# A change to a kernel

A Trainium2 kernel in raw Bass. Each change is traced through the code before it is run; then its result is given, and at the end why.

## The inputs

From the reference program:

~~~python
D_MODEL = 1024
BATCH = 1
SEQ = 256
DEPTH = 2
GRID_W = 64
CTX_LEN = 256
D_MIX = 1024
HEAD_DIM = 64
EPS = 1e-6
A_GROUPS = 4
A_WIDTH = A_GROUPS * HEAD_DIM
CHUNK = 128
B_HEADS = 8
B_KV_HEADS = 2
B_GROUP = B_HEADS // B_KV_HEADS
B_WIDTH = B_HEADS * HEAD_DIM
B_KV_WIDTH = B_KV_HEADS * HEAD_DIM
Q_BLOCK = 128
ATTN_SCALE = HEAD_DIM ** -0.5
ROPE_THETA = 10000.0
HALF_ROT = HEAD_DIM // 2
ROPE_FREQS = HALF_ROT // 2
C_HEADS = 4
C_WIDTH = C_HEADS * HEAD_DIM
M_CHUNK = 128
F_BIAS_LO = 3.0
F_BIAS_HI = 6.0
SPLIT_SIZES = (A_WIDTH, A_WIDTH, A_WIDTH,
               B_WIDTH, B_KV_WIDTH, B_KV_WIDTH, B_WIDTH,
               C_WIDTH, C_WIDTH, C_WIDTH, C_WIDTH, C_WIDTH, 4 * C_HEADS)
D_IN = 3 * A_WIDTH + 2 * B_WIDTH + 2 * B_KV_WIDTH + 5 * C_WIDTH + 4 * C_HEADS
N_MIXERS = 4
N_HEADS = D_MODEL // HEAD_DIM
RMS_EPS = 1e-6
NEG_INF = -1e30
ATTN_QBLOCK = 128
MOBA_BLOCK = 256
MOBA_TOPK = 3
MOBA_QCHUNK = 32
MLA_HEADS = N_HEADS
MLA_Q_LORA = 3 * D_MODEL // 8
def setup_inputs(seed=0):
    out = dict(first_inputs(seed))
    for name, value in second_inputs(seed + 1).items():
        if name != "x":
            out[name + "_2"] = value
    return out
def setup_inputs(seed=0):
    import zlib
    import numpy as np
    out = dict(_drawn_inputs(seed))
    spreads = {}
    factors = {'b_ada': 4.994,
     'g_norm': 6.622,
     'b_s': 8.0,
     'g_q': 8.0,
     'g_k': 8.0,
     'g_head': 8.0,
     'norm_mix_2': 5.507,
     'norm_final_2': 2.846,
     'b_q_norm_2': 8.0,
     'b_kv_norm_2': 8.0,
     'ffn_conv_b_2': 3.706}
    for name, (base, spread) in spreads.items():
        noise = np.random.default_rng([zlib.crc32(name.encode()), seed]).standard_normal(out[name].shape)
        drawn = base * np.exp(spread * noise) if base else spread * noise
        out[name] = jnp.asarray(drawn.astype(out[name].dtype))
    for name, factor in factors.items():
        out[name] = (out[name] * factor).astype(out[name].dtype)
    return out
~~~

## The kernel

This version passes the check below. Parts that the changes do not touch are left out, as marked.

~~~python
from contextlib import ExitStack
import numpy as np
import concourse.bass as bass
from concourse import mybir
F32 = mybir.dt.float32
F32R = mybir.dt.float32r
ALU = mybir.AluOpType
ACT = mybir.ActivationFunctionType
AXX = mybir.AxisListType.X
P = 128
D = 1024
KD = D // P
# ... lines 13 to 31 left out
    at = 0
# ... lines 33 to 41 left out
    at = 0
# ... lines 43 to 92 left out
def ffn_order():
    order = [("gate", 0), ("up", 0)]
    for c in range(NF):
        if c + 1 < NF:
            order += [("gate", c + 1), ("up", c + 1)]
        order.append(("down", c))
    return order
IN_BLOCK = {"au": 0, "av": 1, "az": 2, "bq0": 3, "bq1": 4, "bkv": 5, "bz0": 6, "bz1": 7, "cq": 8, "ck": 9, "cv": 10,
            "co": 11, "cz": 12}
IN_NAMES = ("head0", "head1", "ck", "bq0", "bq1", "cq", "au", "av", "az", "bz0", "bz1", "cz", "co")
# ... lines 103 to 106 left out
UQ_BLOCKS = tuple(sum(len(job) for job in names) for names in UQ_JOBS)
# ... lines 108 to 119 left out
    def raises(self, key, by=1):
        sem = self.sem(key[0])
        self.value[key[0]] += by
        assert key not in self.reached, key
        self.reached[key] = self.value[key[0]]
        return sem, by
    def when(self, key):
        return self.sem(key[0]), 1 if self.known is None else self.known[key]
    def due(self, eng, *keys):
        points = []
        for key in keys:
            while not isinstance(key, list) and key in self.alias:
                key = self.alias[key]
            if isinstance(key, list):
                points += self.due(eng, *key)
            elif key is not None:
                sem, value = self.when(key)
                who = (str(eng.engine), key[0])
                if self.seen.get(who, 0) < value:
                    self.seen[who] = value
                    points.append((sem, value))
        return points
class Use:
    def __init__(self, mem, name, n, fill, free, before):
        self.mem, self.empty = mem, before
        kind = name.rstrip("0123456789")
        self.full = (f"{kind}_filled_by_{fill}", name, n)
        self.read = {who: (f"{kind}_read_by_{who}", name, n) for who in free}
        self.freed = list(self.read.values())
class Buffer:
    def __init__(self, name, mem):
        self.name, self.mem, self.n, self.before = name, mem, 0, []
    def take(self, fill, free):
        u = Use(self.mem, self.name, self.n, fill, free, self.before)
        self.n += 1
        self.before = u.freed
        return u
class Ring:
    def __init__(self, name, mems):
        self.buffers, self.n = [Buffer(f"{name}{i}", m) for i, m in enumerate(mems)], 0
    def take(self, fill, free=("dve",)):
        self.n += 1
        return self.buffers[(self.n - 1) % len(self.buffers)].take(fill, free)
# ... lines 163 to 170 left out
def program(nc, known, stream, first, con, gate_b, b_s, w_s, last_gain, out):
    with ExitStack() as ctx:
        sg = Signals(nc, ctx, known)
        raises, when, due, alias = sg.raises, sg.when, sg.due, sg.alias
# ... lines 175 to 224 left out
        def proj(i, n=1):
            return PROJ[:, i * T:(i + n) * T].rearrange("p (a b) -> p a b", b=T)
# ... lines 227 to 234 left out
        QB, KB, CQ, CK, AU, AZ, BZ, CZ, CO = 0, 4, 5, 7, 9, 11, 13, 17, 19
        twin = [ctx.enter_context(nc.psum_tensor(f"bank{2 * i}", [P, 2, 512], F32)) for i in range(4)]
        banks = Ring("bank", [twin[i // 2][:, i % 2] for i in range(8)]).buffers
# ... lines 238 to 241 left out
        GBANK = ring_of(banks[0:4])
        ABANK = ring_of(banks[4:8])
        BESIDE = ring_of(banks[2:8])
        PBANK, ORBANK = ring_of(banks[0:2]), ring_of(banks[6:8])
        SPARE = Ring("spare", [PROJ[:, 6144 + 512 * i:6656 + 512 * i] for i in range(4)])
        PAIR_SCORES = ([ring_of(banks[2:3]), ring_of(banks[3:4])], [ring_of(banks[2::-2]), ring_of(banks[3::-2])])
        PAIR_TURNED = [ring_of(banks[4:5]), ring_of(banks[5:6])]
        OPAIR = ring_of(banks[6:8])
        tile = Ring("tile", TILE)
        small, large = ring_of(tile.buffers[0:5]), ring_of(tile.buffers[5:8])
# ... lines 252 to 255 left out
        def take(n, split=True, at=None):
            got = []
            for j in range(n):
                c = Chunk()
                c.i = len(chunks)
                if at is None:
                    r = len(in_ring) % RAW
                    c.raw = raw[r]
                    c.loaded = (f"raw{r}_loaded", c.i)
                    c.before = in_ring[-RAW] if len(in_ring) >= RAW else None
                    in_ring.append(c)
                else:
                    c.raw = at[j]
                    c.loaded = (f"borrowed{c.i}_loaded", c.i)
                    c.before = None
                c.used = None
                c.n = CHUNK
                c.split = split
                if split:
                    c.s = len(split_list)
                    c.w = (whi[c.s % SPLIT], wlo[c.s % SPLIT])
                    c.hi = [("weight_hi_made", c.s, h) for h in range(2)]
                    c.lo = [("weight_lo_made", c.s, h) for h in range(2)]
                    split_list.append(c)
                chunks.append(c)
                got.append(c)
            return got
# ... lines 283 to 312 left out
        def keep_clock(e, bank, n, *after):
            for point in due(e, ("ones_set",), *after):
                e.wait_ge(*point)
            for _ in range(n):
# ... lines 317 to 327 left out
        class AdaPair:
# ... lines 329 to 332 left out
            def take(self, ring, copied_by="dve"):
                self.row, self.turned = ring.take("pe", (copied_by,)), ring.take("pe", ("dve",))
# ... lines 335 to 348 left out
            def turn(self, e):
                for point in due(e, self.row.freed, self.turned.empty, ("x0_loaded", 0)):
                    e.wait_ge(*point)
                for j, src in enumerate((2, 3, 0, 1) if self.i < 4 else range(4)):
                    mm = nc.tensor.transpose(self.turned.mem[:, P * j:P * (j + 1)], self.room[:, P * src:P * (src + 1)],
                                             ident)
                mm.then_inc(*raises(self.turned.full))
# ... lines 356 to 384 left out
        class AdaBeside:
# ... lines 386 to 393 left out
            def pe_step(self, e, n):
                if n % 2 == 0 and n > 0:
                    self.pairs[n // 2 - 1].turn(e)
# ... lines 397 to 407 left out
        def start(pairs):
            s = stage("start")
            sq = [tile.take("act", ("pe",) if k % 2 else ("dve",)) for k in range(KD)]
            spare_banks = ring_of(banks[4:7])
# ... lines 412 to 415 left out
            tmp = [others.take("dve", ("act", "dve")) for _ in range(KD)]
# ... lines 417 to 424 left out
            def pe(e):
# ... lines 426 to 435 left out
                pairs[0].turn(e)
# ... lines 437 to 443 left out
                pairs[1].turn(e)
# ... lines 445 to 450 left out
                pairs[2].turn(e)
# ... lines 452 to 459 left out
                pairs[3].turn(e)
# ... lines 461 to 562 left out
        class HalvesNorm:
            def __init__(self, l, wo, gain_ready):
# ... lines 565 to 568 left out
                self.tot = [ABANK.take("pe", ("act",)) for _ in range(2)]
                self.ri = tile.take("act", ("dve",))
                others = ring_of([b for b in tile.buffers if b.mem is not self.ri.mem])
                self.tmp = [others.take("dve", ("act", "dve")) for _ in range(KD)]
# ... lines 573 to 596 left out
            def pool(self, e):
                first = self.sq[0]
                for q in self.sq[1:KD - 2]:
                    for point in due(e, first.full, q.full):
                        e.wait_ge(*point)
                    nc.gpsimd.tensor_tensor(first.mem[:], first.mem[:], q.mem[:], ALU.add).then_inc(*raises(q.read["pool"]))
                    e.wait_ge(*when(q.read["pool"]))
# ... lines 604 to 676 left out
        class SquareSum:
            def __init__(self, name, src, nk, reader=("act",)):
                self.name, self.src, self.nk = name, src, nk
                self.sq = [tile.take("act", ("pe",)) for _ in range(nk)]
# ... lines 681 to 697 left out
        class PairedSquares:
            def __init__(self, name, reader=("act",)):
                self.name = name
                self.sq = [tile.take("act", ("pool",)) for _ in range(KD // 2)]
# ... lines 702 to 719 left out
            def pool(self, e):
                first = self.sq[0]
                for q in self.sq[1:]:
                    for point in due(e, first.full, q.full):
                        e.wait_ge(*point)
                    nc.gpsimd.tensor_tensor(first.mem[:], first.mem[:], q.mem[:], ALU.add).then_inc(
                        *raises(q.read["pool"]))
                    e.wait_ge(*when(q.read["pool"]))
                nc.gpsimd.tensor_tensor(first.mem[:, 0:SEQ], first.mem[:, 0:SEQ], first.mem[:, SEQ:2 * SEQ],
                                        ALU.add).then_inc(*raises(("halves_added", self.name)))
# ... lines 730 to 743 left out
        def scaled_operand(name, src, nk, gain, ready, op_free, lo, dst=0, summed=None, gain_ready=None, given_by=None):
# ... lines 745 to 799 left out
        class Job:
            def __init__(self, parts, who, evict, turn=None):
                self.parts, self.who, self.evict, self.turn = parts, who, evict, turn
# ... lines 803 to 805 left out
        def product(name, jobs, op_block, bank=None):
# ... lines 807 to 818 left out
            mine = [c for j in heads for c in j.head] + [c for j in jobs for c, *_ in j.parts if c is not None]
            first = mine[0]
            def fill_bank(e, j):
# ... lines 822 to 833 left out
                if j.turn is not None:
                    t, rows, width = j.turn
# ... lines 836 to 860 left out
            def split_next(e, who, j):
                if j.frees_head:
                    split_ahead(e, who, j.head[1].s + 1 + SPLIT)
                for c, *_ in j.parts:
# ... lines 865 to 900 left out
        def fm_jobs(c, n, who, evict, first_token=0, order=range(KD)):
# ... lines 902 to 908 left out
        def tm_parts(c, lo, n, tts, at=0, first_token=0):
# ... lines 910 to 915 left out
        def copy_out(who, ins_out, ins_in, func=ACT.Copy, scale=1.0):
# ... lines 917 to 919 left out
        def projections(l, op_block, chunks_in):
# ... lines 921 to 923 left out
            def to(at, who, func=ACT.Copy, tokens=n):
                def evict(e, u, t, view):
                    dst = proj(at, 2)[:, :, 0:tokens] if t is None else proj(at + t)[:, 0, :]
# ... lines 927 to 934 left out
            keys = Job([(None, lambda m: m[:], KD, lambda k: (head(k, 0, P), op(k, 0, T)))], "dve",
                       lambda e, u: nc.vector.tensor_copy(proj(KB)[:, 0, :], u.mem[:]).then_inc(*raises(u.read["dve"])))
# ... lines 937 to 948 left out
            ck = fm_jobs(cs["ck"], T, "act", to(CK, "act", tokens=T))
            cq = fm_jobs(cs["cq"], n, "act", to(CQ, "act"))
            au = fm_jobs(cs["au"], n, "act", to(AU, "act", ACT.Gelu_apprx_tanh))
# ... lines 952 to 957 left out
            cz = fm_jobs(cs["cz"], n, "act", to(CZ, "act", ACT.Silu))
            co = fm_jobs(cs["co"], n, "act", to(CO, "act", ACT.Sigmoid))
            first_jobs = cv + [keys]
            for j, bank in zip(first_jobs, (*banks[0:4], banks[7])):
                j.ring = ring_of([bank])
            if l:
                co[0].ring = ring_of([Buffer("bank9", None)])
            p = product(f"proj{l}", first_jobs + ck + q + cq + au + av + az + bz + cz + co, op_block, PBANK)
# ... lines 966 to 968 left out
            for name, jobs in (("q", q), ("ck", ck), ("cv", cv), ("cq", cq), ("au", au), ("av", av), ("az", az),
                               ("bz", bz), ("cz", cz), ("co", co)):
                s.jobs.update({f"{name}_{i}": j for i, j in enumerate(jobs)})
            s.ready = lambda *names: [k for x in names for i in range(8) if f"{x}_{i}" in s.jobs
                                      for k in s.jobs[f"{x}_{i}"].u.freed]
# ... lines 974 to 977 left out
            def given(name):
                j, st = s.jobs[name], stage(f"proj{l}_{name}")
# ... lines 980 to 982 left out
            def emptied(name):
                j, st = s.jobs[name], stage(f"proj{l}_{name}_out")
# ... lines 985 to 995 left out
            def filled_together(names, nm):
                jobs, st = [s.jobs[name] for name in names], stage(f"proj{l}_together")
# ... lines 998 to 1009 left out
            def filled(name):
                stage(f"proj{l}_{name}_in").pe = lambda e: p.fill_bank(e, s.jobs[name])
            def moved(name, bank):
                u, v = s.jobs[name].u, bank.take("pe", (s.jobs[name].who,))
                u.mem, u.empty = v.mem, v.empty
                v.freed[:] = u.freed
            s.given, s.emptied, s.give_gates, s.filled, s.moved = given, emptied, give_gates, filled, moved
            return s
        class HeadNorms:
# ... lines 1019 to 1025 left out
            def square(self, b):
                l, (at, m, g, ready), st = self.l, self.blocks[b], stage(f"qk{self.l}_square")
                t = self.t[b] = small.take("act", ("dve",))
                def act(e):
                    for point in due(e, ready, t.empty):
                        e.wait_ge(*point)
                    nc.scalar.activation(t.mem[:, 0:m], proj(at)[:, 0, 0:m], ACT.Square).then_inc(*raises(t.full))
                st.act = act
            def scale(self, b):
# ... lines 1035 to 1051 left out
                def dve(e):
                    for point in due(e, ("head_factor", l, b)):
                        e.wait_ge(*point)
                    x = proj(at)[:, 0, 0:m]
# ... lines 1056 to 1058 left out
            def rotate_keys(self):
                l, st, t = self.l, stage(f"k{self.l}_rotate"), self.t["k"]
                plain = [BESIDE.take("pe", ("dve",)) for _ in range(2)]
                turned = [BESIDE.take("pe", ("dve",)) for _ in range(2)]
                self.k_ready = t.freed
                def pe(e):
                    kn = proj(KB)[:, 0, :]
# ... lines 1066 to 1091 left out
            def rotate(self, b):
                l, (at, m, g, ready), st, t = self.l, self.blocks[b], stage(f"q{self.l}_rotate"), self.t[b]
                turned = self.ring.take("pe", ("dve",))
                x = proj(at)[:, 0, 0:SEQ]
# ... lines 1096 to 1114 left out
        class CausalPairs:
# ... lines 1116 to 1120 left out
            def take_step(self, n):
                what, p = n
                if what == "score":
                    self.S[p] = [b.take("pe", ("act",)) for b in banks[2:4]]
                    self.E[p] = [b.take("act", ("pe",)) for b in tile.buffers[2 * (p % 4):2 * (p % 4) + 2]]
                    self.E[p][0].freed[:] = [self.E[p][1].read["pe"]]
                if what == "turn":
                    self.T[p] = [b.take("pe", (self.turned_by,)) for b in banks[4:6]]
# ... lines 1129 to 1135 left out
            def pe_step(self, e, n):
# ... lines 1137 to 1158 left out
                if what == "turn":
# ... lines 1160 to 1237 left out
        class HeadPairs:
# ... lines 1239 to 1245 left out
            def take_step(self, j):
                if j < self.n:
                    self.S.append([r.take("pe", ("act",)) for r in self.rings])
                    self.E.append([tile.take("act", ("pe",)) for _ in range(2)])
# ... lines 1250 to 1261 left out
            def scores(self, e, j):
# ... lines 1263 to 1265 left out
                for r, h, rows in self.heads(j):
                    nc.tensor.matmul(self.S[j][r].mem[:, 0:nkb * P], proj(QB + p)[rows, 0, c0:c0 + P],
                                     KDUP[rows, h // 4, kb0 * P:(kb0 + nkb) * P], start=True,
                                     stop=True).then_inc(*raises(self.S[j][r].full))
            def turn(self, e, j):
                p, c0, kb0, nkb = self.blocks[j]
                for r in range(2):
                    for point in due(e, ("p_normed", self.name, j, r), self.T[j][r].empty):
                        e.wait_ge(*point)
                    for b in range(nkb):
                        mm = nc.tensor.transpose(self.T[j][r].mem[:, b * P:(b + 1) * P],
                                                 self.E[j][r].mem[:, b * P:(b + 1) * P], ident)
                    mm.then_inc(*raises(self.T[j][r].full))
# ... lines 1279 to 1288 left out
            def pe_step(self, e, j):
                if j < self.n:
                    self.scores(e, j)
                if self.lag <= j < self.n + self.lag:
                    self.turn(e, j - self.lag)
# ... lines 1294 to 1317 left out
            def invert_first(self):
                self.inverted = 1
                stage(f"{self.name}_first").dve = lambda e: self.invert(e, 0)
# ... lines 1321 to 1339 left out
            def gate(self, e, j):
                p, c0, kb0, nkb = self.blocks[j]
                for point in due(e, self.E[j][1].read["pe"]):
                    e.wait_ge(*point)
                z = proj(BZ + p)[:, 0, c0:c0 + P]
                nc.vector.tensor_tensor(z, self.O[j].mem[:, 0:P], z, ALU.mult).then_inc(*raises(self.O[j].read["dve"]))
# ... lines 1346 to 1360 left out
            def late(self, e, who, j):
                if who == "dve" and self.lag + 1 < j <= self.n + self.lag + 1:
                    self.gate(e, j - self.lag - 2)
# ... lines 1364 to 1386 left out
        class Gmlp:
# ... lines 1388 to 1394 left out
            def centre(self):
# ... lines 1396 to 1405 left out
                def pool(e):
                    for point in due(e, self.pr.ready("au", "az")):
                        e.wait_ge(*point)
                    for j in range(2):
                        u, z = proj(AU + j)[:, 0, 0:self.n], proj(AZ + j)[:, 0, 0:self.n]
                        nc.gpsimd.tensor_tensor(u, u, z, ALU.mult).then_inc(*raises(("u_gated", l, j)))
                st.dve, st.pool = dve, pool
            def square(self):
                st, l = stage(f"gmlp{self.l}_square"), self.l
                self.sq = [large.take("act", ("dve",)) for _ in range(self.nh)]
# ... lines 1416 to 1445 left out
            def mix(self):
                st, l = stage(f"gmlp{self.l}_mix"), self.l
                self.bank = [self.ring.take("pe", ("dve",)) for _ in range(2)]
                self.mixed = self.bank[-1].full
                def pe(e):
                    for point in due(e, ("v_normed", l), self.ws_key):
                        e.wait_ge(*point)
                    for j in range(2):
                        for point in due(e, self.bank[j].empty):
                            e.wait_ge(*point)
                        for tt in range(self.ntt):
                            for g in (2 * j, 2 * j + 1):
                                mm = nc.tensor.matmul(
                                    self.bank[j].mem[64 * (g % 2):64 * (g % 2) + 64, tt * P:(tt + 1) * P],
                                    AV[:, tt, g, :], WST[:, g, :], start=True, stop=True, skip_group_check=True)
                        mm.then_inc(*raises(self.bank[j].full))
# ... lines 1462 to 1469 stand in the diff
                            e.wait_ge(*point)
                        bias = BS[:, l, j, :].unsqueeze(1).broadcast_to([P, self.ntt, P])
# ... lines 1472 to 1482 stand in the diff
                self.l, self.pr = l, pr
                self.ntt = TT if l == 0 else SEQ // P
                self.units = {}
            def gates(self):
                return GATE[:].rearrange("p t (d g h) -> p d g t h", d=2, g=2)
            def log_forget(self):
                st, l, gates = stage(f"gate{self.l}_log"), self.l, self.gates()
# ... lines 1490 to 1511 left out
            def turn_keys(self):
                st, l = stage(f"keys{self.l}_turn"), self.l
                kb = [BESIDE.take("pe", ("act",)) for _ in range(2)]
                def pe(e):
                    for point in due(e, self.pr.ready("ck"), ("x0_loaded", 0)):
                        e.wait_ge(*point)
                    for j in range(2):
                        for point in due(e, kb[j].empty):
                            e.wait_ge(*point)
                        for tt in range(TT):
                            mm = nc.tensor.transpose(kb[j].mem[:, tt * P:(tt + 1) * P],
                                                     proj(CK + j)[:, 0, tt * P:(tt + 1) * P], ident)
# ... lines 1524 to 1533 left out
            def cumulate(self):
                st, l = stage(f"gate{self.l}_sum"), self.l
# ... lines 1536 to 1566 left out
            def running_maxima(self):
                st, l = stage(f"gate{self.l}_max"), self.l
# ... lines 1569 to 1594 left out
            def carry_maxima(self):
                st, l = stage(f"gate{self.l}_carry"), self.l
                gb = BESIDE.take("pe", ("dve",))
                blocks = self.W.rearrange("p (b h) -> p b h", h=4)
                at = [slice(8 + t0, 25 + t1, 16 + t1 - t0) for t0, t1 in zip(*ORDER)]
                by = [slice(t0, 5 + t1, 4 + t1 - t0) for t0, t1 in zip(*ORDER)]
# ... lines 1601 to 1638 left out
            def row_maxima(self):
                st, l = stage(f"gate{self.l}_rows"), self.l
# ... lines 1641 to 1661 left out
            def token_maxima(self):
                st, l = stage(f"gate{self.l}_tokens"), self.l
# ... lines 1664 to 1704 left out
            def update(self, i):
                st, l, kw = stage(f"state{self.l}_update"), self.l, self.kw
                up = BESIDE.take("pe", ("dve",))
                kw.freed[:] = [up.full]
                def pe(e):
                    for point in due(e, kw.full, up.empty, self.pr.ready("cv"), ("va_ones_set",)):
                        e.wait_ge(*point)
                    for d in range(2):
                        for h in range(4):
                            at = 130 * d + (h // 2) * 65
                            mm = nc.tensor.matmul(up.mem[64 * (h % 2):64 * (h % 2) + 64, at:at + 65],
                                                  kw.mem[:, 256 * d + h * HD:256 * d + (h + 1) * HD],
                                                  VA[:, ORDER[d][i], h, :], start=True, stop=True,
                                                  skip_group_check=True)
                    mm.then_inc(*raises(up.full))
                def dve(e):
                    for point in due(e, up.full, ("decay_rows", l, 1), ("state", l, i)):
                        e.wait_ge(*point)
                    for d in range(2):
                        for j in range(2):
                            at = 130 * d + j * 65
                            nc.vector.scalar_tensor_tensor(STATE[:, d, i + 1, j, :], STATE[:, d, i, j, :],
                                                           DECP[:, d, ORDER[d][i], j:j + 1], up.mem[:, at:at + 65],
                                                           ALU.mult, ALU.add).then_inc(
                                *(raises(up.read["dve"]) if d and j else tick("dve")))
                alias[("state", l, 0)] = ("state_zeroed",)
                alias[("state", l, i + 1)] = up.read["dve"]
                st.pe, st.dve = pe, dve
            def head(self, at, tt, h):
                return proj(at + h // 2)[64 * (h % 2):64 * (h % 2) + 64, 0, tt * P:(tt + 1) * P]
            def begin(self, tt):
                st, l = stage(f"chunk{self.l}_begin"), self.l
                u = self.units[tt] = Piece()
                u.D = [banks[2 + d].take("pe", ("dve",)) for d in range(2)]
                u.S = [banks[4 + r].take("pe", ("dve",)) for r in range(2)]
                u.I = [banks[6 + r].take("pe", ("dve",)) for r in range(2)]
                u.e = [small.take("dve", ("pe",)) for _ in range(2)]
                self.L.freed[:] = self.Z.freed[:] = [u.D[1].full]
                state = [ORDER[d].index(tt) for d in range(2)]
                def pe(e):
# ... lines 1745 to 1752 left out
                    for j in range(2):
                        for r in range(2):
                            mm = nc.tensor.matmul(u.S[r].mem[:, P * j:P * (j + 1)], self.head(CK, tt, 2 * j + r),
# ... lines 1756 to 1795 left out
            def finish(self, tt):
                st, l, u = stage(f"chunk{self.l}_finish"), self.l, self.units[tt]
                A = [banks[2 + r].take("pe", ("dve",)) for r in range(2)]
# ... lines 1799 to 1803 left out
                out = proj(CQ, 2)[:, :, tt * P:(tt + 1) * P].rearrange("p j (r c) -> p r j c", r=2)
# ... lines 1805 to 1857 left out
        class RecurrentOut:
            def __init__(self, l, pr, last):
                self.l, self.pr, self.last = l, pr, last
                self.ring = BESIDE if l == 0 else ring_of(banks[5:6])
# ... lines 1862 to 1864 left out
                self.h = [proj(CQ + j)[:, 0, 0:self.n] for j in range(2)]
            def square(self):
                st, l, n, ng = stage(f"recurrent{self.l}_square"), self.l, self.n, self.ng
                self.sq = [large.take("act", ("dve",)) for _ in range(2)]
# ... lines 1869 to 1901 left out
            def turn(self):
                st, l = stage(f"recurrent{self.l}_turn"), self.l
                self.bank = [self.ring.take("pe", ("dve",)) for _ in range(1 if l else 2)]
                n = self.n
                self.turned = [self.bank[0].mem[:, n * j:n * j + n] if l else self.bank[j].mem[:, 0:n] for j in range(2)]
                def pe(e):
                    for j in range(2):
                        for point in due(e, ("h_normed", l, j), self.bank[-1 if l else j].empty):
                            e.wait_ge(*point)
                        for tt in range(self.ntt):
                            mm = nc.tensor.transpose(self.turned[j][:, tt * P:(tt + 1) * P],
                                                     self.h[j][:, tt * P:(tt + 1) * P], ident)
                        if l == 0:
# ... lines 1915 to 1922 stand in the diff
                def pool(e):
# ... lines 1924 to 1929 stand in the diff
            def give(self):
                st, l = stage(f"recurrent{self.l}_given"), self.l
                def dve(e):
                    for j in range(2):
                        for point in due(e, self.bank[j].full):
                            e.wait_ge(*point)
                        nc.vector.tensor_scalar(self.h[j], self.bank[j].mem[:, 0:self.n], vec("g_head", 2 * l + j), None,
                                                ALU.mult).then_inc(*raises(self.bank[j].read["dve"]))
                st.dve = dve
            def gate(self, js=(0, 1)):
                st, l, n = stage(f"recurrent{self.l}_gate"), self.l, self.n
# ... lines 1941 to 1947 stand in the diff
                                                           ALU.mult).then_inc(
                                *raises(self.bank[0].read["dve"] if j else ("c_joined", l)))
                        else:
                            nc.vector.tensor_tensor(z, z, self.h[j], ALU.mult).then_inc(*raises(("c_gated", l, j)))
                st.dve = dve
        def w_out_product(l, cs, op_block, gate):
            n = T if l == 0 else SEQ
            jobs = []
            def half_job(c, t, v, f):
                q = slice(SEQ * v, SEQ * v + SEQ)
                def evict_half(e, u):
                    for point in due(e, gate):
# ... lines 1960 to 1964 left out
            for i, c in enumerate(cs):
                def evict(e, u, t, view, i=i):
                    blocks = ((2 * i + t, view),) if t is not None else tuple((2 * i + b, view[:, b]) for b in range(2))
                    for point in due(e, gate):
# ... lines 1969 to 2050 left out
            def pool(e):
                for what, n in plan:
                    what.pool_step(e, n)
# ... lines 2054 to 2081 left out
        def rotate(name, n_groups, group, nb, lhsT, cos, sin, ready, tables_ready=None):
# ... lines 2083 to 2088 left out
            def take_step(n):
                what, i = n
                if what == "turn":
# ... lines 2092 to 2094 left out
            def pe_step(e, n):
                what, i = n
                if what == "turn":
# ... lines 2098 to 2101 left out
            def step(e, who, n):
# ... lines 2103 to 2106 left out
                if what == "turn":
# ... lines 2108 to 2115 left out
            def pool_step(e, n):
                what, i = n
                if what == "turn":
# ... lines 2119 to 2125 left out
        def swap_by_dma(name, n_groups, group, cos, sin, ready, tables_ready):
# ... lines 2127 to 2144 left out
            def step(e, who, n):
# ... lines 2146 to 2149 left out
                if what == "turn":
# ... lines 2151 to 2157 left out
            def pool_step(e, n):
                what, i = n
                if what == "turn":
# ... lines 2161 to 2167 left out
        def ffn(l, wo, op_free, lo, hidden):
# ... lines 2169 to 2179 left out
            acc = [b.take("pe", ("dve",)) for b in banks[4:8]]
            pad = [PROJ[:, 8192 + 516 * i:8192 + 516 * (i + 1)].rearrange("p (a b) -> p a b", b=SEQ + 2)
                   for i in range(2)]
            g, up, t1, t2 = [], [], [], []
            for c in range(NF):
                g.append(GBANK.take("pe", ("dve",)))
                up.append(GBANK.take("pe", ("dve",)))
                t1.append(tile.take("act", ("dve",)))
                t2.append(tile.take("dve", ("act", "dve")))
                by["gate", c].used, by["up", c].used = g[c].full, up[c].full
# ... lines 2190 to 2237 left out
            def pe(e):
                both = [(g[0], by["gate", 0]), (up[0], by["up", 0])]
# ... lines 2240 to 2249 left out
                for what, c, ch in order[2:]:
                    if what == "gate":
# ... lines 2252 to 2258 left out
            def act(e):
# ... lines 2260 to 2263 left out
                for c in range(NF):
                    j = 2 * c
                    split_hi(e, by["gate", c].s + (3 if c else 4))
                    for point in due(e, ("gate_scaled", l, c), t1[c].empty):
                        e.wait_ge(*point)
                    for b in range(2):
                        nc.scalar.activation(t1[c].mem[:, b * SEQ:(b + 1) * SEQ],
# ... lines 2271 to 2275 left out
                    nc.scalar.activation(t1[c].mem[:], t1[c].mem[:], ACT.Gelu).then_inc(*raises(("gelu_made", l, c)))
# ... lines 2277 to 2286 left out
            def dve(e):
# ... lines 2288 to 2291 left out
                for c in range(NF):
                    j = 2 * c
                    split_lo(e, by["gate", c].s + (3 if c else 4))
# ... lines 2295 to 2302 left out
                    for tap in (1, 0):
                        for b in range(2):
                            x = t1[c].mem[:, b * SEQ:(b + 1) * SEQ]
# ... lines 2306 to 2320 left out
                    nc.vector.tensor_tensor(t2[c].mem[:], t1[c].mem[:], t2[c].mem[:], ALU.mult).then_inc(*raises(t2[c].full))
# ... lines 2322 to 2335 left out
            for c in range(NF):
                g[c].freed[:] = [("gate_scaled", l, c)]
                t1[c].freed[:] = [t2[c].full]
# ... lines 2339 to 2425 left out
            def pool(e):
                for point in due(e, bank.freed):
                    e.wait_ge(*point)
                nc.gpsimd.tensor_tensor(kr, kr, con_("cosm"), ALU.mult).then_inc(*tick("pool"))
                e.wait_ge(*ticked("pool"))
                nc.gpsimd.tensor_tensor(kr, kr, t.mem[:, 0:SEQ], ALU.add).then_inc(*raises(t.read["pool"]))
                for point in due(e, t.freed, factor_ready):
                    e.wait_ge(*point)
                nc.gpsimd.tensor_tensor(kr, kr, factor(0), ALU.mult).then_inc(*raises(("shared_key_given",)))
# ... lines 2435 to 2441 left out
        for i, at in enumerate(((None, area[0]), (area[1], area[2]), (area[3], area[4]), (None, None))):
# ... lines 2443 to 2448 left out
        for l in range(2):
# ... lines 2450 to 2456 left out
            if l == 0:
                nm.first, early = pr.product, []
                ada = [take(2, False) for _ in range(ADA // 2 + 2)]
# ... lines 2460 to 2463 left out
            gm = Gmlp(l, pr, ("w_s_loaded", l))
            rc = Recurrent(l, pr)
            job = pr.given
            if l == 0:
# ... lines 2468 to 2470 left out
                rc.log_forget()
                pr.emptied("keys")
                job("ck_0")
                rc.cumulate()
                hn.square("k")
                job("ck_1")
                rc.running_maxima()
                hn.scale("k")
                job("q_0")
                rc.turn_keys()
                rc.carry_maxima()
                rc.weigh_keys(0)
                job("q_1")
                rc.row_maxima()
                rc.update(0)
                rc.weigh_keys(1)
                job("q_2")
                rc.token_maxima()
                rc.update(1)
                rc.weigh_keys(2)
                job("q_3")
                job("cq_0")
                rc.update(2)
                hn.rotate_keys()
                job("cq_1")
                order, fill_ = (2, 3, 0, 1), ["au_0", "au_1", "av_0", "av_1", "az_0", "az_1", "bz_0", "bz_1", "bz_2",
                                              "bz_3", "cz_0", "cz_1", "co_0", "co_1"]
            else:
# ... lines 2499 to 2505 left out
                rc.log_forget()
                pr.emptied("keys")
                job("ck_0")
                rc.cumulate()
                hn.square("k")
                job("ck_1")
                rc.running_maxima()
                hn.scale("k")
                pr.filled("q_0")
                rc.carry_maxima()
                rc.turn_keys()
                rc.weigh_keys(0)
                pr.emptied("q_0")
                hn.square(0)
                job("q_1")
                rc.row_maxima()
                rc.update(0)
                rc.weigh_keys(1)
                hn.scale(0)
# ... lines 2525 to 2532 stand in the diff
                hn.rotate(0)
                job("au_0")
                rc.update(2)
                job("av_0")
                order, fill_ = (0, 1), ["az_0", "bz_0", "bz_1", "cz_0", "co_0"]
            left = iter(fill_)
            hn.ring = ring_of(banks[4:6])
            b = 0 if l == 0 else 2
            for tt in order:
                rc.begin(tt)
                rc.score(tt)
                if l:
                    hn.square(b)
                job(next(left))
                if b:
# ... lines 2548 to 2556 stand in the diff
            hn.ring = BESIDE
            hn.rotate(3)
            mo = RecurrentOut(l, pr, rc.last)
            mo.square()
            if l == 0:
                gm.centre()
                job("bz_2")
                mo.scale()
                gm.square()
                job("bz_3")
                mo.turn()
                gm.scale()
                job("cz_0")
                gm.mix()
                job("cz_1")
                gm.gate()
                mo.give()
                between = {0: lambda: job("co_0"), 1: lambda: job("co_1"), 2: mo.join_gates}
                after = {3: lambda: mo.gate((0,)), 4: lambda: mo.gate((1,))}
            else:
# ... lines 2577 to 2583 stand in the diff
            at = HeadPairs(f"attn{l}", blocks,
                           lambda p, hn=hn, pr=pr: [hn.k_ready, hn.q_ready[p], pr.values, pr.ready("bz")], LAG, PAIR_SCORES[l])
            at.last_outs = {at.n - 2: banks[2], at.n - 1: banks[3]} if l == 0 else {at.n - 3: banks[2], at.n - 2: banks[3]}
            m = T if l == 0 else SEQ
# ... lines 2588 to 2594 stand in the diff
            if l == 0:
                room = [proj(i)[:, 0, :] for i in (CK, CK + 1)]
                beside_pairs = [AdaPair(0, 4 + i, ada[i], room[i]) for i in range(2)]
                beside_pairs += [AdaPair(1, i, ada[2 + i], room[i % 2]) for i in range(ADA // 2)]
                mod = AdaBeside(beside_pairs, PBANK, wo_chunks[0])
                for p in beside_pairs:
                    if p.i == 5:
                        gate_made[p.l] = p
                gain_made = [k for p in beside_pairs if p.l == 1 and p.i < 4 for k in p.made()]
            for j in range(at.steps):
                if j in split_at:
                    attend_step(f"attn{l}_split_hi", "split_hi", sp, split_at[j])
                attend_step(f"attn{l}_heads", "heads", at, j)
                if j in between:
                    between[j]()
# ... lines 2610 to 2612 left out
                if j in split_at:
                    attend_step(f"attn{l}_split_lo", "split_lo", sp, split_at[j])
# ... lines 2615 to 2620 left out
            gm_mixed[l] = gm.mixed
            for k in range(2):
                y_keys[k].append(gm.ready[k])
                y_keys[6 + k] += mo.ready[k]
            for j, (p, *_) in enumerate(blocks):
# ... lines 2626 to 2754 left out
        at = CausalPairs("moba", [lambda p, r: (qkv.qk[rows(r), p, :], qkv.qk[rows(r), 8 + p, :])],
                         lambda b, h: qkv.v[:, b, h * HD:(h + 1) * HD],
                         lambda p: [rt.ready[p // 2], rt.ready[4 + p // 2]], lambda p: qkv.v_ready[p // 2],
                         "act", "dve", low)
        swap_before = {first_qkv + qkv.at[f"q{g}"] + 6: [g] for g in range(4)}
        swap_before[first_qkv + 6].append(4)
        swap_before.update({first_qkv + qkv.at[f"k{g}"] + 6: [4 + g] for g in range(1, 4)})
# ... lines 2762 to 2765 left out
        Ra, Rb = (lambda i, what=what: [(rt, (what, i))] for what in ("turn", "add"))
        s_, n_, t_, w_ = (lambda p, names=names: [(at, (what, p)) for what in names] for names in
                          (("score", "max", "exp"), ("norm",), ("turn", "turned"), ("weigh", "out")))
# ... lines 2769 to 2850 left out
        block_of = {name: i for i, name in enumerate(n for names in UQ_JOBS for job in names for n in job)}
        given = {n: mq[i].u.freed for job, i in job_of.items() for n in job}
# ... lines 2853 to 2856 left out
        at = CausalPairs("mla", [lambda p, r: (QN[rows(r), block_of[f"n{p}"], :], KN[rows(r), p, :]),
                                 lambda p, r: (QN[few_rows(p, r), block_of[f"r{p // 2}"], :], lat(5)[few_rows(p, r)])],
                         lambda b, h: V3[:, b, h * HD:(h + 1) * HD],
                         lambda p: [given[f"n{p}"], rq.ready[p // 2], mk[p // 2].u.freed, ("shared_key_given",)],
                         lambda p: [mv[2 * (p // 4) + t].u.freed for t in range(2)], "dve", "pe", high)
# ... lines 2862 to 2864 left out
        full = lambda what, i: [(what, ("fill", i)), (what, ("act", i)), (what, ("dve", i))]
        L, (J, K, V_) = (lambda i: full(Jobs(la), i)), (
            lambda i, name=name: full(Jobs(mj, True), MLA_ORDER.index(f"{name}{i}")) for name in "QKV")
        Ra, Rb = (lambda i, what=what: [(rq, (what, i))] for what in ("turn", "add"))
        M = lambda i: [(mix1, i)]
        Z = lambda name: [(Jobs(mj, True), ("low", MLA_ORDER.index(name)))]
        sc, mx, ex, n_, tu, tk, we, ou = (lambda p, what=what: [(at, (what, p))] for what in (
            "score", "max", "exp", "norm", "turn", "turned", "weigh", "out"))
# ... lines 2873 to 2894 left out
        def _(sp):
# ... lines 2896 to 2928 left out
        def _(pe):
# ... lines 2930 to 2933 left out
        def _(act):
# ... lines 2935 to 2938 left out
        def _(dve):
# ... lines 2940 to 2943 left out
        def _(pool):
# ... lines 2945 to 2957 left out
def lay_out(i):
# ... lines 2959 to 2968 left out
        at = [256 * IN_BLOCK[name] for name in ("bkv", "cv")] + [256 * IN]
# ... lines 2970 to 2989 left out
    def ffn_chunks(l):
        part = {"gate": blocks(a["ffn_w_gate_2"][l], 256), "up": blocks(a["ffn_w_up_2"][l], 256),
# ... lines 2992 to 2999 left out
    for names in UQ_JOBS:
        w = [uq[:, 2 * int(n[1]):2 * int(n[1]) + 2, :64] if n[0] == "n" else uq[:, 4 * int(n[1]):4 * int(n[1]) + 4, 64:]
             for job in names for n in job]
# ... lines 3003 to 3037 left out
~~~

## The check

Each version is built for the chip and then run in the instruction-level simulator with its race detector on. The run must end, and the outputs must be finite and agree with the reference within bounds. A version can fail by a data race, a semaphore race, a deadlock, NaN or inf, wrong values, a read of memory that it has not written, or a refusal by the build. The simulator fills memory that was never written with NaN and refuses most reads of bytes that still belong to an earlier tile.

## Change 1, to the kernel above

~~~diff
--- before.py
+++ after.py
@@ -1462,8 +1462,10 @@
                 st.pe = pe
             def gate(self):
                 st, l, n = stage(f"gmlp{self.l}_gate"), self.l, self.n
-                t1 = [large.take("dve", ("dve",)) for _ in range(2)]
-                self.ready = [t.read["dve"] for t in t1]
+                who = "pool" if l else "dve"
+                t1 = [Buffer(f"gmlp_sum{j}", proj(CK + j)[:, 0, 0:n]).take("dve", (who,)) if l else large.take("dve", (who,))
+                      for j in range(2)]
+                self.ready = [t.read[who] for t in t1]
                 def dve(e):
                     for j in range(2):
                         for point in due(e, self.bank[j].full, t1[j].empty, ("u_gated", l, j), ("b_s_loaded",)):
@@ -1472,11 +1474,21 @@
                         nc.vector.tensor_tensor(t1[j].mem[:, 0:n].rearrange("p (t q) -> p t q", q=P),
                                                 self.bank[j].mem[:, 0:n].rearrange("p (t q) -> p t q", q=P), bias,
                                                 ALU.add).then_inc(*raises(self.bank[j].read["dve"]))
-                        for point in due(e, self.bank[j].freed):
+                        if l == 0:
+                            for point in due(e, self.bank[j].freed):
+                                e.wait_ge(*point)
+                            y = proj(AU + j)[:, 0, 0:n]
+                            nc.vector.tensor_tensor(y, y, t1[j].mem[:, 0:n], ALU.mult).then_inc(
+                                *raises(t1[j].read["dve"]))
+                def pool(e):
+                    for j in range(2):
+                        for point in due(e, self.bank[j].freed, ("u_gated", l, j)):
                             e.wait_ge(*point)
                         y = proj(AU + j)[:, 0, 0:n]
-                        nc.vector.tensor_tensor(y, y, t1[j].mem[:, 0:n], ALU.mult).then_inc(*raises(t1[j].read["dve"]))
+                        nc.gpsimd.tensor_tensor(y, y, t1[j].mem[:, 0:n], ALU.mult).then_inc(*raises(t1[j].read["pool"]))
                 st.dve = dve
+                if l:
+                    st.pool = pool
         ORDER = ((2, 3, 0, 1), (3, 2, 1, 0))
         class Recurrent:
             def __init__(self, l, pr):
@@ -1915,8 +1927,7 @@
                             mm.then_inc(*raises(self.bank[j].full))
                     if l:
                         mm.then_inc(*raises(self.bank[0].full))
-                self.ready = [[("c_joined", l)] if l and j == 0 else self.bank[0].freed if l else [("c_gated", l, j)]
-                              for j in range(2)]
+                self.ready = [[("c_gates" if l else "c_gated", l, j)] for j in range(2)]
                 st.pe = pe
             def join_gates(self):
                 st, l, n = stage(f"recurrent{self.l}_gates"), self.l, self.n
@@ -1924,6 +1935,9 @@
                     for point in due(e, self.pr.ready("cz", "co")):
                         e.wait_ge(*point)
                     for j in range(2):
+                        if l:
+                            for point in due(e, self.bank[0].freed if j else ("c_joined", l)):
+                                e.wait_ge(*point)
                         z, o = proj(CZ + j)[:, 0, 0:n], proj(CO + j)[:, 0, 0:n]
                         nc.gpsimd.tensor_tensor(z, z, o, ALU.mult).then_inc(*raises(("c_gates", l, j)))
                 st.pool = pool
@@ -1941,7 +1955,8 @@
                 def dve(e):
                     for j in js:
                         z = proj(CZ + j)[:, 0, 0:n]
-                        for point in due(e, self.bank[0].full if l else self.bank[j].freed, ("c_gates", l, j)):
+                        for point in (due(e, self.bank[0].full, self.pr.ready("cz")) if l else
+                                      due(e, self.bank[j].freed, ("c_gates", l, j))):
                             e.wait_ge(*point)
                         if l:
                             nc.vector.scalar_tensor_tensor(z, self.turned[j], vec("g_head", 2 * l + j), z, ALU.mult,
@@ -2525,8 +2540,8 @@
                 hn.square(1)
                 pr.filled("cq_0")
                 rc.token_maxima()
+                rc.update(1)
                 pr.emptied("cq_0")
-                rc.update(1)
                 hn.rotate_keys()
                 rc.weigh_keys(2)
                 hn.scale(1)
@@ -2548,9 +2563,10 @@
                     hn.rotate(b - 1)
                 if l == 0:
                     hn.square(b)
-                rc.finish(tt)
+                    rc.finish(tt)
                 hn.scale(b)
                 if l:
+                    rc.finish(tt)
                     (gm.centre, gm.square)[tt]()
                 job(next(left))
                 b += 1
@@ -2577,7 +2593,9 @@
                 after = {}
                 gm.scale()
                 mo.scale()
-                between = {0: lambda: (pr.moved("co_0", banks[4]), job("co_0"), gm.mix(), mo.turn(), mo.join_gates(), at.invert_first(), gm.gate()), 1: mo.gate,
+                between = {0: lambda: (pr.moved("co_0", banks[4]), job("co_0"), mo.turn(), at.invert_first(), mo.gate()),
+                           1: lambda: (gm.mix(), gm.gate()),
+                           3: mo.join_gates,
                            4: lambda: weights_ahead(wo_chunks[0].s + 1)}
             kinds = ((0, 0, 4), (SEQ, 2, 2)) if l == 0 else ((0, 0, 4),)
             blocks = [(p, q0 + qt * P, kb0, nkb) for p in range(4) for q0, kb0, nkb in kinds for qt in range(2)]
@@ -2588,7 +2606,7 @@
             y_keys = [[] for _ in range(8)]
             sp = SplitOperand(f"y{l}", [proj(b)[:, 0, 0:m] for b in
                                         (AU, AU + 1, BZ, BZ + 1, BZ + 2, BZ + 3, CZ, CZ + 1)], m, y_keys, pr.used)
-            split_at = {2: 0, 3: 1, 5: 6, 6: 7} if l == 0 else {2: 0, 3: 1, 4: 6, 5: 7}
+            split_at = {2: 0, 3: 1, 5: 6, 6: 7} if l == 0 else {3: 0, 4: 1, 7: 6, 9: 7}
             per = at.n // 4
             for p in range(4):
                 split_at[min(per * (p + 1) + LAG + 2, at.steps - 1)] = 2 + p
~~~

### Trace

1. The diff, hunk by hunk.
 - Gmlp.gate: at l=1 the sum `t1[j]` moves from the `large` tiles to `proj(CK + j)[:, 0, 0:n]`. The multiply into AU moves from DVE to pool, with a new key family `gmlp_sum_read_by_pool`.
 - RecurrentOut.turn: `self.ready` becomes `[("c_gates", 1, j)]` at l=1 and stays `("c_gated", 0, j)` at l=0.
 - join_gates: pool at l=1 also waits for `("c_joined", l)` (j=0) or `self.bank[0].freed` (j=1).
 - RecurrentOut.gate: at l=1 DVE waits for `pr.ready("cz")` instead of `c_gates`.
 - Layer 1 schedule: `rc.update(1)` goes ahead of `pr.emptied("cq_0")`; `rc.finish(tt)` goes behind `hn.scale(b)`.
 - `between` at l=1: co, turn, invert and mo.gate at step 0; mix and gm.gate at step 1; join_gates at step 3.
 - `split_at` at l=1 becomes {3:0, 4:1, 7:6, 9:7}.

2. Names and keys of the new buffer. `Buffer("gmlp_sum0", ...)` has `before = []`, so `t1[j].empty` is an empty list, and `due` accepts lists. `take("dve", ("pool",))` builds `("gmlp_sum_read_by_pool", "gmlp_sum0", 0)` and the same for gmlp_sum1. Each is raised once, by pool, only at l=1: values 1 and 2 if the family starts at zero. `self.ready = [t.read[who] ...]` names the same keys, and `y_keys[k].append(gm.ready[k])` takes them for blocks 0 and 1. At l=0 `who` is "dve" and the lines are the old ones under `if l == 0:`. The dve branch at l=1 never raises a key that only pool owns. One more semaphore is needed; the total is not printed.

3. Does the DVE write of CK overrun a reader of CK? An empty `before` means no direct wait on those readers. CK = 7, and T is 512 by the areas used, so the bytes are columns 3584:3840 and 4096:4352. Printed layer 1 readers are the PE transposes in turn_keys and the PE score matmuls in begin, `self.head(CK, tt, 2 * j + r)`, for tt 0 and 1. DVE waits for `self.bank[j].full`, raised by the mix matmul, which PE issues in step 1 of attention after all of those. The Trainium skill (TensorE) says that matmuls start and complete in program order, so the mix increment covers the earlier reads. ACT's write of CK came before them through `pr.ready("ck")`. The `room` pairs on CK are built only under `l == 0`, and ACT's rewrite of CK comes later. SPARE begins at column 6144 and `pad` at 8192, clear of CK. The `area` borrowings are left out; nothing printed puts one on CK.

4. Does pool read a finished sum? DVE's add carries `raises(self.bank[j].read["dve"])`, and pool waits for `self.bank[j].freed`, which is that key, before it multiplies. That increment is on the writing instruction itself. The other operand, AU, was written by pool in centre, and pool waits for `("u_gated", l, j)`. All three operands are SBUF, so pool touches no PSUM. DVE reads the bank and the bias only.

5. DVE and pool now write CZ in the other order at l=1. First DVE: `z = turned * g_head * z`, waiting for bank full and `pr.ready("cz")`, which covers ACT's Silu eviction. For j=0 it raises `("c_joined", 1)`; for j=1 `bank[0].read["dve"]`. Then pool: for j=0 it waits c_joined, for j=1 `bank[0].freed`, then does z = z * o and raises c_gates. Its first wait includes `pr.ready("cz", "co")`, so the Sigmoid is written. The product is the same apart from rounding order. Split blocks 6 and 7 wait for `mo.ready[k]`, now c_gates, so the split cannot see the half product. Closed by `self.ready = [[("c_gates" if l else "c_gated", l, j)] ...]`.

6. Could the reordering inside `between` deadlock? Step 0: PE fills co in bank 4 and transposes into bank 5, whose inputs come from `mo.scale()`, queued earlier. DVE runs invert_first, which depends on step 0's exponentials on ACT, then mo.gate, which needs bank 5 and cz. The co eviction on ACT needs none of those DVE results. Step 1: PE scores, then mix with `v_normed` from the earlier `gm.scale()`; DVE adds; pool multiplies. Step 3: pool's join needs step 0's DVE work and co. Every wait listed here points backwards.

7. Banks at that point. Bank 5 is freed by mo.gate's DVE read in step 0; the turn use of bank 5 at step LAG waits for it through `T[j][r].empty`. gm.mix's ring is set in left-out lines. If it is 6 and 7, the weighted outputs come after the step 1 gate unless LAG is tiny; in any case `take` chains the uses in stage order. No two live uses share a bank without a wait.

8. Do keys of `split_at` collide? At l=1 there are 8 blocks, so `per` is 2 and the loop writes at `2*(p+1) + LAG + 2`. With LAG 2: 6, 8, 10 and 12 or the last step; the fixed keys 3, 4, 7, 9 stay free. With LAG 3 the loop would hit 7 and 9 and drop splits 6 and 7. With LAG 1 the old key 5 would already have been overwritten, and with LAG 0 old key 4, so both are excluded by the passing code. LAG itself is not printed. The chosen odd steps 7 and 9 fit LAG 2, but that leaves a residual doubt, not a finding.

9. Do the splits come late enough or cause a cycle? Split 0 on ACT at step 3 waits for pool's multiply from step 1, whose own waits are for DVE step 1 and, through it, PE step 1: all earlier in their queues. Split 6 at step 7 waits for pool's join from step 3. ACT's own co eviction is at step 0. No cycle.

10. `rc.update(1)` before `pr.emptied("cq_0")`. PE already has cq's fill in front of update either way. update takes a BESIDE bank (2 to 7), cq is in PBANK (0, 1). `kw` was produced by weigh_keys(1), earlier. DVE's update waits `up.full`, which needs PE past the cq fill, and that fill does not wait on its own eviction. The same shape stands earlier: carry_maxima, with DVE reading a PE bank, lies between `filled("q_0")` and `emptied("q_0")`. weigh_keys(2) still follows both.

11. `rc.finish` after `hn.scale(b)`. Does scale need something only finish frees? The printed part of scale waits for `("head_factor", l, b)` and scales Q columns; `t[b]` was taken in square, before. rotate, which takes a bank of 4 or 5, already stands before finish, so S in those banks does not appear to be held until finish. Lines 1035 to 1051 and finish's body are left out. finish writes CQ, which hn does not touch. gm.centre's pool at tt=0 needs az_0, queued by this trip's first `job(next(left))`.

12. Weighing: no fault is found in the printed lines. Unseen values, LAG and the borrowed areas, hold the remaining risk. The riskiest new access is DVE's write into CK with an empty `before`; `due(e, self.bank[j].full, ...)` together with PE's in-order completion closes it. The forecast is that the run ends with agreeing outputs.

Verdict before the run: it passes the check (chance of passing: 80 in 100).

### Result

The version passed the check. It also gave the right result on a Trainium2 chip.

## Why change 1 passed

A near version deadlocked:

~~~text
DeadlockException: Deadlock detected!
simulate(): machine quiescent with 7 timeline(s) still parked — deadlock:
  Core 0: DVE waits for PE, PE waits for PL, PL waits for DVE.
  Core 0: DVE is stuck at I-11558 (EventSemaphore, just before kernel.py:1473): tile_read_by_pe (Sem138) is 19 and must be >= 21. PE I-3402 (Matmult, kernel.py:1285) would add 1, but comes 17 instructions after I-3383, where PE is stuck; 26 more instructions would add to it.
  Core 0: PE is stuck at I-3383 (EventSemaphore, just before kernel.py:1276): p_normed (Sem156) is 34 and must be >= 35. PL I-13122 (TensorTensor, kernel.py:1332) would add 1, but PL is stuck at it; 45 more instructions would add to it.
[cut]
~~~

From that version to this one:

~~~diff
--- before.py
+++ after.py
@@ -1464,5 +1464,6 @@
                 st, l, n = stage(f"gmlp{self.l}_gate"), self.l, self.n
                 who = "pool" if l else "dve"
-                t1 = [large.take("dve", (who,)) for _ in range(2)]
+                t1 = [Buffer(f"gmlp_sum{j}", proj(CK + j)[:, 0, 0:n]).take("dve", (who,)) if l else large.take("dve", (who,))
+                      for j in range(2)]
                 self.ready = [t.read[who] for t in t1]
                 def dve(e):
~~~

The easiest place to break was the DVE add in `Gmlp.gate` at l=1, now queued at attention step 1. `HeadPairs.take_step` takes exponential tiles with `tile.take("act", ("pe",))`, and `large` is `ring_of(tile.buffers[5:8])`, the same buffers. A sum taken from `large` makes DVE wait, through `t1[j].empty`, for the reader of whatever tile used the slot before, which in the message below is PE.

The near version did that. Its message says DVE needs `tile_read_by_pe` at 21 and has 19. The next increment is PE I-3402, behind I-3383, which waits for `p_normed` (34 of 35). That increment is Pool's I-13122, and Pool waits for DVE. That last wait is likely for a DVE inverse queued behind the stuck add; its line is left out.

This version gives the sum its own `Buffer(f"gmlp_sum{j}", proj(CK + j)[:, 0, 0:n])`, whose `before` is `[]`, so the add carries no tile wait. The bytes stay safe because `due(e, self.bank[j].full, ...)` waits for the mix matmul, issued after the printed PE reads of CK; the TensorE page says that matmuls complete in program order.

The deciding rule, from the code and the message: a ring slot adds a wait for its previous user, and that user must not depend on later work in the waiter's queue.

The trace in hindsight. The forecast was right, but its reasons reach only half of the cause. Step 3 decided it by closing the overrun of CK, the price of the private buffer. Step 6 asked about deadlock, yet did not test `t1[j].empty`, so it missed that leaving `large` is what removes the cycle; step 12 likewise ranks only the overrun. 

Step 8 left LAG open: the recount gives keys 7 and 9 for LAG 3, which would drop splits 6 and 7; the passing result makes that unlikely. Steps 2, 7 and 11 rested on left-out lines: the semaphore total, the ring of `gm.mix`, and the bodies of `scale` and `finish`. The result settles those doubts for this build, and the chip result was right too.

To carry over. When a stage moves later among stages that take from the same ring, check whose read frees the slot it gets and whether that reader depends on work queued behind the waiting instruction. If the stage gets a private buffer instead, check what orders it after the old readers of those bytes.
